# Two-layer gated convolutional mixer with sixteen-expert top-two routed layers

A Trainium2 kernel in raw Bass for eight cores, and a series of changes to it. Each change is traced through the code, then its result is given.

The kernel unrolls two layers over 17 token tiles of 128 rows, grouped into nine blocks. Python generators, resumed by `Run` in order of estimated time, record instructions through `Sched.add`, which takes each one's reads, writes and explicit earlier operations; `runner` then emits one in-order list per engine with semaphore waits. The mixer half passes SBUF tiles and PSUM banks around through `Ring` objects, stores rows to `x1d`, and scatters each token's gate and number into `gd` at its two chosen slots. The expert half streams 48 weight units per layer through the 16 arena slots in `units`, some of them first copied to DRAM as bf16 by `stage_thread`, and scatter-adds gated expert rows into `x1d`. A `fallback` region runs when an expert's count exceeds `CAP`, and `final` normalises the last layer and writes the output.

## The inputs

The reference program's inputs, by name, type and shape, before any split over the cores:

~~~text
x: float32 [2, 8192, 1024]
w_in: float32 [2, 1024, 2048]
b_in: float32 [2, 2048]
v_ln_g: float32 [2, 512]
v_ln_b: float32 [2, 512]
w_spatial: float32 [2, 4, 128, 128]
b_spatial: float32 [2, 4, 128]
conv_w: float32 [2, 31, 512]
conv_b: float32 [2, 512]
gn_g: float32 [2, 512]
gn_b: float32 [2, 512]
w_out: float32 [2, 1024, 1024]
b_out: float32 [2, 1024]
ln1_g: float32 [2, 1024]
ln1_b: float32 [2, 1024]
w_router: float32 [1024, 16]
router_bias: float32 [16]
w_gate: float32 [2, 16, 1024, 512]
w_up: float32 [2, 16, 1024, 512]
w_down: float32 [2, 16, 512, 1024]
ln2_g: float32 [2, 1024]
ln2_b: float32 [2, 1024]
~~~

## The kernel

This version passes the check below. Parts that the changes do not touch are left out, as marked.

~~~python
import numpy as np
import concourse.bass as bass
import concourse.mybir as mybir
from concourse.bass_utils import run_bass_kernel_spmd
from contextlib import ExitStack
F32 = mybir.dt.float32
BF16 = mybir.dt.bfloat16
AF = mybir.ActivationFunctionType
ALU = mybir.AluOpType
AX = mybir.AxisListType
D = 1024
DEPTH = 2
NT = 17
TOK = NT * 128
NE = 16
ALPHA = (2.0 * DEPTH) ** 0.25
EPS = 1e-5
CW = 31
CAP = 384
NSLOT = NE * CAP
BIG = 65536.0
NCORES = 8
I32 = mybir.dt.int32
DT_SIZE = {F32: 4, BF16: 2, I32: 4}
CELL = 256
class Op:
    __slots__ = ("eng", "fn", "deps", "dma", "idx", "sig", "sigval", "sem", "semval", "noinst", "t1", "group")
class Sched:
    ENGS = ("pe", "act", "dve", "pool", "sp")
    NDMA = {"pool": 32, "sp": 24, "act": 8}
    def __init__(self, prefix=""):
        self.prefix = prefix
        self.ops = {e: [] for e in self.ENGS}
        self.cells = {}
        self.dma_n = {q: 0 for q in self.NDMA}
        self.free = {e: 0.0 for e in self.ENGS}
        self.dma_free = 0.0
        self.last = None
    @staticmethod
    def _is_chip(ap):
        return type(ap.tensor).__name__ in ("SBTensorHandle", "PSumTensorHandle")
    def _cells(self, ap):
# ... lines 43 to 80 left out
        return res
    def add(self, eng, fn, reads=(), writes=(), dma=False, extra_deps=(), dur=0.1, nbytes=0, group=None):
        op = Op()
        op.eng, op.fn, op.dma, op.sig = eng, fn, dma, False
# ... lines 85 to 157 left out
    def tails(self):
        out = []
        for eng in self.ENGS:
            real = [o for o in self.ops[eng] if o.fn is not None and not o.dma and not o.noinst]
            if real:
                out.append(real[-1])
            last = {}
            for o in self.ops[eng]:
                if o.dma:
                    last[o.sem] = o
            out.extend(last.values())
        return out
    def make_sems(self, nc, es):
        sems = {}
        for eng in self.ENGS:
            sems[("eng", eng)] = es.enter_context(nc.semaphore(self.prefix + "s_" + eng))
        for q, k in self.NDMA.items():
            for i in range(min(k, self.dma_n[q])):
                sems[("dma", q, i)] = es.enter_context(nc.semaphore("%sd_%s%d" % (self.prefix, q, i)))
        self.sems = sems
        return sems
    def number(self):
        for eng in self.ENGS:
            cnt = 0
            for op in self.ops[eng]:
                if op.sig and not op.dma:
                    cnt += 1
                    op.sigval = cnt
    def emit(self, nc, block):
        block.tensor(self.runner("pe"))
        block.scalar(self.runner("act"))
        block.vector(self.runner("dve"))
        block.gpsimd(self.runner("pool"))
        block.sync(self.runner("sp"))
    def wait_all(self, e, ops):
        for d in ops:
            if d.dma:
                e.wait_ge(self.sems[("dma",) + d.sem], d.semval)
            else:
                e.wait_ge(self.sems[("eng", d.eng)], d.sigval)
    def runner(self, eng):
            lst = self.ops[eng]
            sems = self.sems
            def body(e):
                waited = {}
                for op in lst:
# ... lines 204 to 211 left out
                    if op.dma:
                        key = ("dma",) + op.sem
                        prev = op.semval - 16
                        if prev > 0 and waited.get(key, 0) < prev:
                            e.wait_ge(sems[key], prev)
                            waited[key] = prev
# ... lines 218 to 229 left out
    def __init__(self, ap_f32, words):
        self.base = ap_f32
        self.words = words
        self.off = 0
    def reset(self, off=0):
        self.off = off
    def alloc(self, shape, dtype):
        n = 1
        for s in shape[1:]:
            n *= s
        nbytes = n * DT_SIZE[dtype]
        nbytes = (nbytes + CELL - 1) // CELL * CELL
        w = nbytes // 4
        assert self.off + w <= self.words, ("arena overflow", self.off, w, self.words)
        v = self.base[0:shape[0], self.off:self.off + w]
        self.off += w
        if dtype != F32:
            v = v.bitcast(dtype)
        v = v[:, 0:n]
        if len(shape) == 2:
            return v
        names = "abcdefg"[: len(shape) - 1]
        pat = "p (" + " ".join(names) + ") -> p " + " ".join(names)
        kw = {names[i]: shape[i + 1] for i in range(len(names) - 1)}
        return v.rearrange(pat, **kw)
class Run:
    def __init__(self, S):
        self.S = S
        self.ths = []
        self.now = 0.0
    def spawn(self, gen, t=None):
        self.ths.append([self.now if t is None else t, gen, None])
    def go(self):
        while self.ths:
# ... lines 264 to 278 left out
            except StopIteration:
                self.ths.remove(best)
                continue
            if y is None:
                if self.S.last is not None:
                    best[0] = max(best[0], self.S.last.t1)
            elif callable(y):
# ... lines 286 to 288 left out
class Ring:
    def __init__(self, items):
        self.items = [[0.0, x] for x in items]
    def poll(self):
        return min(t for (t, _) in self.items) if self.items else None
    def get(self):
        yield self.poll
        while not self.items:
            yield self.poll
        it = min(self.items, key=lambda q: q[0])
        self.items.remove(it)
        return it[1]
    def put(self, x, t):
        self.items.append([t, x])
NB = 256
NU = 16
NPRE = 11
STAGED = (4, 5, 7, 8, 10, 11, 13, 14)
UNIT = 8192
ORDER = tuple((q % 4) * 4 + q // 4 for q in range(16))
NJ = CAP // 128
NSEG = NSLOT // 128
def build_program():
    nc = bass.Bass("TRN2", target_bir_lowering=False, dynamic_dma_scratch_size=8192)
    x1b = [nc.dram_tensor("x1b", [TOK, D], BF16).ap()] * DEPTH
    gd = [nc.dram_tensor("gd%d" % l, [NSLOT, 2], F32).ap() for l in range(DEPTH)]
    wst = [[nc.dram_tensor("wst%d_%d" % (l, u), [128, 4096], BF16).ap() for u in range(3 * len(STAGED))] for l in range(DEPTH)]
    x1d = nc.dram_tensor("x1d", [TOK, D], F32).ap()
    dr = {}
    def din(name, shape):
        dr[name] = nc.dram_tensor(name, list(shape), F32, kind="ExternalInput").ap()
        return dr[name]
# ... lines 321 to 343 left out
    out_d = nc.dram_tensor("out", [2048, D], F32, kind="ExternalOutput").ap()
    S = Sched()
    RUN = Run(S)
    AW = 181248 // 4
    blocks = [(0, 1)] + [(1 + 2 * b, 2) for b in range(8)]
    nblk = len(blocks)
    with ExitStack() as es:
        def sb(name, shape, dt):
            return es.enter_context(nc.sbuf_tensor(name, list(shape), dt))
# ... lines 353 to 393 left out
        ps = es.enter_context(nc.psum_tensor("ps", [128, 8, 512], F32))
        A = Arena(arena_t[:, :], AW)
        units = [A.alloc((128, 4096), BF16) for _ in range(NU)]
        moe0 = A.off
        def unit3(u, k):
            return units[u].rearrange("p (k f) -> p k f", k=k)
# ... lines 400 to 428 left out
        ybR = Ring([6, 7])
        def ncols(ap):
            n = 1
            for (_, c) in list(ap.ap)[1:]:
                n *= int(c)
            return n
        def mm(out, lhsT, rhs, start, stop, tp=None):
            d = max(0.06, ncols(rhs) * 0.00047 * (4 if rhs.dtype == F32 else 1))
            if tp is None:
                return S.add("pe", lambda e: e.matmul(out, lhsT, rhs, start=start, stop=stop),
                             reads=[lhsT, rhs], writes=[out], dur=d)
            return S.add("pe", lambda e: e.matmul(out, lhsT, rhs, start=start, stop=stop, tile_position=tp),
                         reads=[lhsT, rhs], writes=[out], dur=d)
        def tr(out, in_, idn):
            return S.add("pe", lambda e: e.transpose(out, in_, idn), reads=[in_, idn], writes=[out],
                         dur=0.24 if in_.dtype == F32 else 0.13)
        tset = [None]
        SETS = {AF.Gelu_apprx_tanh: "g", AF.Tanh: "g", AF.Sqrt: "q", AF.Exp: "e", AF.Silu: "s"}
        def act(out, in_, func, bias=None, scale=None):
            kw = {}
            if bias is not None:
                kw["bias"] = bias
            if scale is not None:
                kw["scale"] = scale
            d = 0.24 + ncols(out) / 1200.0
            st = SETS.get(func)
            if st is not None and st != tset[0]:
                tset[0] = st
                d += 1.3
            return S.add("act", lambda e: e.activation(out=out, in_=in_, func=func, **kw),
                         reads=[in_, bias, scale], writes=[out], dur=d)
        def acc(out, in_, func, bias, accum):
            kw = {} if bias is None else {"bias": bias}
            return S.add("act", lambda e: e.activation(out=out, in_=in_, func=func, accum_out=accum, **kw),
                         reads=[in_, bias], writes=[out, accum], dur=0.34 + ncols(out) / 1000.0)
        def vdur(eng, out, two):
            n = ncols(out)
            if eng == "pool":
                return 0.2 + n * (0.0021 if two else 0.0012)
            return 0.16 + n / 960.0
        def tsc(eng, out, in0, s1, s2, op0, op1=None):
            d = vdur(eng, out, False)
            if op1 is None:
                return S.add(eng, lambda e: e.tensor_scalar(out=out, in0=in0, scalar1=s1, scalar2=None, op0=op0),
                             reads=[in0, s1], writes=[out], dur=d)
            return S.add(eng, lambda e: e.tensor_scalar(out=out, in0=in0, scalar1=s1, scalar2=s2, op0=op0, op1=op1),
                         reads=[in0, s1, s2], writes=[out], dur=d)
        def stt(out, in0, scalar, in1, op0, op1):
            return S.add("dve", lambda e: e.scalar_tensor_tensor(out=out, in0=in0, scalar=scalar, in1=in1, op0=op0, op1=op1),
                         reads=[in0, scalar, in1], writes=[out], dur=vdur("dve", out, True))
        def tt(eng, out, in0, in1, op):
            return S.add(eng, lambda e: e.tensor_tensor(out=out, in0=in0, in1=in1, op=op),
                         reads=[in0, in1], writes=[out], dur=vdur(eng, out, True))
        def cp(eng, out, in_):
            if eng == "act":
                return act(out, in_, AF.Copy)
            return S.add(eng, lambda e: e.tensor_copy(out=out, in_=in_), reads=[in_], writes=[out],
                         dur=vdur(eng, out, False))
        def any_cp(out, in_):
            return cp("act" if S.free["act"] <= S.free["dve"] else "dve", out, in_)
        def red(out, in_, op):
            return S.add("dve", lambda e: e.tensor_reduce(out=out, in_=in_, axis=AX.X, op=op), reads=[in_], writes=[out],
                         dur=0.16 + ncols(in_) / 960.0)
        def recip(out, in_):
            return S.add("dve", lambda e: e.reciprocal(out=out, in_=in_), reads=[in_], writes=[out],
                         dur=0.1 + ncols(in_) / 150.0)
        def dma(q, out, in_, after=(), nbytes=0, group=None):
            return S.add(q, lambda e: e.dma_start(out=out, in_=in_), reads=[in_], writes=[out], dma=True,
                         extra_deps=after, dur=0.6 if q == "pool" else 0.3, nbytes=nbytes, group=group)
        def memset(eng, ap, val):
            return S.add(eng, lambda e: e.memset(ap, val), writes=[ap], dur=0.2)
        def bn_stats(out, in_):
            return S.add("dve", lambda e: e.bn_stats(out=out, in_=in_), reads=[in_], writes=[out],
                         dur=0.1 + ncols(in_) / 860.0)
        def bn_aggr(out, in_):
            return S.add("dve", lambda e: e.bn_aggr(out=out, in_=in_), reads=[in_], writes=[out], dur=0.2)
        def poolpow(out, in_, k):
            return S.add("pool", lambda e: e.tensor_tensor(out=out, in0=in_, in1=mhalf[:, 0:k], op=ALU.pow),
                         reads=[in_, mhalf[:, 0:k]], writes=[out], dur=0.55)
        memset("pool", ident[:, :], 1.0)
        def asel(out, pattern, base, cm):
            S.add("pool", lambda e: e.affine_select(out=out, in_=out, pattern=pattern, compare_op=ALU.is_ge,
                                                    fill=0.0, base=base, channel_multiplier=cm),
                  reads=[out], writes=[out], dur=0.4)
# ... lines 513 to 536 left out
        def set_bound(e):
            bound[0] = e.alloc_register("slot_bound")
            e.reg_mov(bound[0], NSLOT - 1)
            bound[1] = e.alloc_register("token_bound")
            e.reg_mov(bound[1], TOK - 1)
        S.add("pool", set_bound)
        S.ops["pool"][-1].noinst = True
        F = {}
        def T1():
            return S.last.t1 if S.last is not None else RUN.now
        def W(key):
            return lambda: F.get(key)
        def done(key):
            F[key] = T1()
        def params_thread(l):
            P = prm[l]
# ... lines 553 to 583 left out
            yield
            cp("dve", pc[:, 0:32], ps[:, bk, 0:32])
            cp("dve", P["cwc"][:, :], ps[:, bk, 128:252])
            yield
            mm(ps[:, bk, 0:4], cmat[:, :], pc[:, 16:20], True, True)
            yield
            cp("dve", pc[:, 32:36], ps[:, bk, 0:4])
            tsc("dve", pc[:, 36:40], pc[:, 12:16], 0.5, None, ALU.mult)
            tsc("dve", pc[:, 40:48], pc[:, 20:28], 0.5, None, ALU.mult)
            done(("cwc", l))
            yield
            S.add("pool", lambda e, w=wsp: e.affine_select(out=w[:, :, :], in_=w[:, :, :], pattern=[[0, 4], [-1, 128]],
                                                           compare_op=ALU.is_ge, fill=0.0, base=0, channel_multiplier=1),
                  reads=[wsp[:, :, :]], writes=[wsp[:, :, :]], dur=1.0)
            yield
            pb = ps[:, bk, :].rearrange("p (a b) -> p a b", a=4)
            for h in range(4):
                tr(pb[:, h, :], wsp[:, h, :], ident[:, :])
            yield
            cp("dve", P["WmT"][:, :, :], pb)
            cp("dve", WmT32[:, :, :], pb)
            yield
            for h in range(4):
                mm(pb[:, h, :], bcb[:, h * 128:(h + 1) * 128], WmT32[:, h, :], True, False)
                mm(pb[:, h, :], ones_row[0:1, :], bs_row[0:1, h, :], False, True)
            yield
            cp("dve", P["Ch"][:, :, :], pb)
            banks.put(bk, T1())
            yield
            be = "pool" if l == 0 else "dve"
            for half in range(2):
                for r in (0, 32, 64):
                    rf = rowf[:, half * 768:half * 768 + 768]
                    cp(be, rt[:, :], rf)
                    cp("dve", P["brow"][r:r + 1, half * 768:(half + 1) * 768], rt[r:r + 1, :])
                    if r < 64:
                        tt(be, rf, rf, rt[:, :], ALU.subtract)
                    yield
            done(("params", l))
            l1_load(l)
            if l > 0:
                l2_load(l - 1)
        def l2_load(l):
            dma("sp", l2g_bc, l2g_d[l].partition_broadcast(128), nbytes=524288)
            dma("sp", l2b_bc, l2b_d[l].partition_broadcast(128), nbytes=524288)
        def l1_load(l):
            dma("sp", l1g_bc, l1g_d[l].partition_broadcast(128), nbytes=524288)
            dma("sp", l1b_bc, l1b_d[l].partition_broadcast(128), nbytes=524288)
        def uready(l, u):
            return W(("uf", l, u))
        def load_unit(u, src, after=()):
            return dma("pool", units[u].rearrange("p (a b) -> p a b", a=2), src.rearrange("p (a b) -> p a b", a=2),
                       after=after, nbytes=2 << 20)
        def weights_thread(l):
            for (u, src) in ((0, w_in_d[l, 3]), (1, w_in_d[l, 2]), (2, w_in_d[l, 0]), (3, w_in_d[l, 1]),
                             (9, w_out_d[l, 0]), (10, w_out_d[l, 1])):
                if l > 0:
                    yield W(("un", l - 1, u))
                if l == 0 and u == 2:
                    yield (lambda: 0.0 if "early" in F else None)
                load_unit(u, src, F["early"] if l == 0 and u > 1 else ())
                F[("w", l, u)] = T1()
                yield 0.0
        def fill_thread():
            yield 60.0
            for q in range(DEPTH):
                fills.append(dma("act", gd[q].rearrange("(a p) o -> a p o", p=128), gseg[:, :, :], nbytes=49152))
            mm(ps[:, 7, 0:1], utri[:, :], onesb[:, 0:1], True, True)
            cp("dve", pidx[:, :], ps[:, 7, 0:1])
            for bi, (i0, T) in enumerate(blocks):
                for j in range(T):
                    tsc("pool", gab_a[0][:, 2 * bi + j, :, 1], pidx[:, 0:1].to_broadcast([128, 2]), (i0 + j) * 128.0, None, ALU.add)
                yield RUN.now + 3.0
            cp("pool", gab_a[1][:, 2:, :, 1], gab_a[0][:, 2:, :, 1])
            F["fills"] = RUN.now
        def dk_thread(l):
            yield W(("cwc", l))
            if l > 0:
                for u in (5, 6, 7, 8):
                    yield W(("un", l - 1, u))
            cw3 = prm[l]["cwc"][:, :].rearrange("p (k c) -> p k c", c=4)
            for cc in range(4):
                for (k0, k1) in ((0, 16), (16, CW)):
                    nk = k1 - k0
                    tt("pool" if l == 0 and cc == 3 else "dve", Dk[cc][:, k0:k1, :], cmat[:, :].unsqueeze(1).to_broadcast([128, nk, 128]),
                       cw3[:, k0:k1, cc].unsqueeze(2).to_broadcast([128, nk, 128]), ALU.mult)
                    yield
                done(("dk", l, cc))
        def igather(out, idx, src, after):
            return S.add("pool", lambda e: e.indirect_dma_start(
                out=out, out_offset=None, in_=src, in_offset=bass.IndirectOffsetOnAxis(ap=idx, axis=0),
                bounds_check=bound[1], oob_is_err=False), reads=[idx], writes=[out], dma=True, extra_deps=after,
                dur=1.2, nbytes=1 << 18)
        def iscatter_add(dst, idx, in_, after):
            return S.add("pool", lambda e: e.indirect_dma_start(
                out=dst, out_offset=bass.IndirectOffsetOnAxis(ap=idx, axis=0), in_=in_, in_offset=None,
                bounds_check=bound[1], oob_is_err=False, compute_op=ALU.add), reads=[idx, in_], writes=[], dma=True,
                extra_deps=after, dur=1.6, nbytes=3 << 18)
        def iscatter(dst, idx, in_, after, nbytes):
            return S.add("pool", lambda e: e.indirect_dma_start(
                out=dst, out_offset=bass.IndirectOffsetOnAxis(ap=idx, axis=0), in_=in_, in_offset=None,
                bounds_check=bound[0], oob_is_err=False), reads=[idx, in_], writes=[], dma=True, extra_deps=after,
                dur=1.1, nbytes=nbytes)
        junk_t = [None]
        def ln_tile(xt, g_bc, b_bc, eps, split=False, tail=0):
            q = yield from lnq.get()
            st, mv, r = q
            if tail == 2:
                acc(junk_t[0], xt, AF.Identity, None, mv[:, 0:1])
                yield
                tsc("dve", mv[:, 0:1], mv[:, 0:1], 1.0 / D, None, ALU.mult)
                tsc("dve", st[:, 0:1], mv[:, 0:1], -1.0, None, ALU.mult)
                yield
                acc(junk_t[0], xt, AF.Square, st[:, 0:1], mv[:, 1:2])
                yield
                tsc("dve", mv[:, 1:2], mv[:, 1:2], 1.0 / D, eps, ALU.mult, ALU.add)
            else:
                for c in range(2):
                    bn_stats(st[:, 6 * c:6 * c + 6], xt[:, c * 512:(c + 1) * 512])
                yield
                bn_aggr(mv[:, :], st[:, :])
                yield
                tsc("dve", mv[:, 1:2], mv[:, 1:2], eps, None, ALU.add)
            yield
            poolpow(r[:, 0:1], mv[:, 1:2], 1)
            yield
            tsc("dve", r[:, 1:2], mv[:, 0:1], r[:, 0:1], -1.0, ALU.mult, ALU.mult)
            yield
            if split:
                for c in range(2):
                    act(xt[:, c * 512:c * 512 + 512], xt[:, c * 512:c * 512 + 512], AF.Identity, bias=r[:, 1:2], scale=r[:, 0:1])
                lnq.put(q, T1())
                for c in range(2):
                    v = slice(c * 512, c * 512 + 512)
                    tt("dve", xt[:, v], xt[:, v], g_bc[:, v], ALU.mult)
                    tt("dve", xt[:, v], xt[:, v], b_bc[:, v], ALU.add)
                return
            act(xt, xt, AF.Identity, bias=r[:, 1:2], scale=r[:, 0:1])
            lnq.put(q, T1())
            yield
            tt("pool" if S.free["pool"] + 1.4 < S.free["dve"] and not tail else "dve", xt, xt, g_bc, ALU.mult)
            yield
            tt("dve", xt, xt, b_bc, ALU.add)
            yield
        def bc3(a2, k):
            return a2.unsqueeze(2).to_broadcast([128, a2.shape[1], k])
        def bc1(a2, t):
            return a2.unsqueeze(1).to_broadcast([128, t, a2.shape[1]])
        def route_block(l, bi, T, last):
            nx = [0]
            def tmp(n, dt=F32):
                q = nx[0]
                nx[0] += 1
                v = rsc[:, q * 96:q * 96 + 96]
                if dt != F32:
                    v = v.bitcast(dt)
                return v[:, 0:n]
            def t3(a):
                return a.rearrange("p (t e) -> p t e", t=T)
            def g3(a):
                return a.rearrange("p (g e) -> p g e", e=4)
            E, G = T * NE, T * 4
            g0 = 2 * (bi % 6)
            lgv = lg_t[:, g0:g0 + T, :]
            idxs, gab, cov = (q[:, 2 * bi:2 * bi + T] for q in (idxs_a[l], gab_a[l], cov_t))
            mx, sm = tmp(T), tmp(T)
            ex, sc, sel, k1, e1, e2 = tmp(E), tmp(E), tmp(E), tmp(E), tmp(E), tmp(E)
            m1, m2, gk = tmp(G), tmp(G), tmp(G)
            eb = tmp(E, BF16)
# ... lines 753 to 763 left out
            def first_max(m, srcv, eq):
                red(m, g3(srcv), ALU.max)
                tt("dve", g3(k1), g3(srcv), bc3(m, 4), ALU.is_equal)
                tt("dve", g3(k1), g3(k1), bc1(pri[:, :], G), ALU.mult)
                red(gk, g3(k1), ALU.max)
                tt("dve", g3(eq), g3(k1), bc3(gk, 4), ALU.is_equal)
# ... lines 770 to 841 left out
        def mixer(l):
            P = prm[l]
            pcol, WmT, Ch, brow = P["pcol"], P["WmT"], P["Ch"], P["brow"]
            full = [bi for bi in range(nblk) if not (l > 0 and bi == 0)]
            X = {}
            def cols(bi):
                return (96, 32) if bi not in full else (0, 128 * blocks[bi][1])
            def in_tile(bi, j, i):
                xt = yield from xR.get()
                X[i] = xt
                if l == 0:
                    dma("sp", xt, x_d[i * 128:(i + 1) * 128, :], nbytes=1 << 19)
                else:
                    after = [d for g in range(4) for d in y_adds[l - 1][g][-NJ:]]
                    x1_reads[l - 1][i] = dma("sp", xt, x1d[i * 128:(i + 1) * 128, :], after=after, nbytes=1 << 19)
                yield
                if l > 0:
                    yield from ln_tile(xt, l2g_bc, l2b_bc, EPS / ALPHA ** 2)
                xc = yield from xciR.get()
                cp("act", xc, xt)
                yield
                bk = yield from banks.get()
                pt = ps[:, bk, :].bitcast(BF16).rearrange("p (a b) -> p a b", a=8)
                for k in range(8):
                    tr(pt[:, k, :], xc[:, k * 128:(k + 1) * 128], identb[:, :])
                xciR.put(xc, T1())
                yield
                (cp("act", xTb[bi % 2][:, :, j * 128:(j + 1) * 128], pt) if l == 0 and bi < 2 else
                 any_cp(xTb[bi % 2][:, :, j * 128:(j + 1) * 128], pt))
                banks.put(bk, T1())
                done(("xT", l, bi, j))
                if bi not in full:
                    xR.put(xt, T1())
            def x_thread():
                for bi in range(nblk):
                    i0, T = blocks[bi]
                    if bi >= 2:
                        yield W(("pdone", l, bi - 2))
                        yield W(("vdone", l, bi - 2))
                    for j in range(T):
                        RUN.spawn(in_tile(bi, j, i0 + j))
                    yield 0.0
            def x_ready(bi):
                return lambda: (max(F[("xT", l, bi, j)] for j in range(blocks[bi][1]))
                                if all(("xT", l, bi, j) in F for j in range(blocks[bi][1])) else None)
            def h_evict(bi, cc, bk, n, sg):
                hh = hbufs[bi % 2][:, cc, 30:30 + n]
                pg, pa = ps[:, bk, 0:n], ps[:, bk, 256:256 + n]
                act(sg[:, 0:n], pg, AF.Tanh, bias=pcol[:, 36 + cc:37 + cc], scale=0.5)
                yield
                tsc("pool", sg[:, 0:n], sg[:, 0:n], 0.5, 0.5, ALU.mult, ALU.add)
                yield
                stt(hh, pa, pcol[:, 8 + cc:9 + cc], sg[:, 0:n], ALU.add, ALU.mult)
# ... lines 895 to 897 left out
                if bi == 0:
                    tsc("dve", hh, hh, hm[:, 0:1], None, ALU.mult)
                    yield
                if bi + 1 < nblk:
# ... lines 902 to 1042 left out
            def u_evict(bi, f2, bk, n):
                for q in range(2):
                    fc = 2 * f2 + q
                    act(guT[0][:, fc, 0:n], ps[:, bk, q * 256:q * 256 + n], AF.Gelu_apprx_tanh, bias=pcol[:, fc:fc + 1])
                banks.put(bk, T1())
                done(("u", l, bi, f2))
                yield
# ... lines 1050 to 1086 left out
            def o_tile(bi, j, bk):
# ... lines 1088 to 1092 left out
                yield
                yield from ln_tile(xt, l1g_bc, l1b_bc, EPS, bi == nblk - 1)
                x1_stores[l][i] = dma("sp", x1d[i * 128:(i + 1) * 128, :], xt,
                                      after=[x1_reads[l - 1][i]] if l else [], nbytes=1 << 19)
                yield 0.0
                xb = yield from xbR.get()
                def xb_out():
                    cp("act", xb, xt)
                    xb_stores[l].append(dma("sp", x1b[l][i * 128:(i + 1) * 128, :], xb, nbytes=1 << 18))
                    xbR.put(xb, T1())
                if bi < nblk - 1:
                    xb_out()
                x32 = yield from x32R.get()
                for h in range(2):
                    b2 = yield from banks.get()
                    pb = ps[:, b2, :].rearrange("p (a b) -> p a b", a=4)
                    for q in range(4):
                        tr(pb[:, q, :], xt[:, (4 * h + q) * 128:(4 * h + q + 1) * 128], ident[:, :])
                    yield
                    any_cp(x32[:, 4 * h:4 * h + 4, :], pb)
                    banks.put(b2, T1())
                    yield
                if bi == nblk - 1:
                    xb_out()
                xR.put(xt, x1_stores[l][i].t1)
                b2 = yield from banks.get()
                for k in range(8):
                    mm(ps[:, b2, 0:NE], x32[:, k, :], wr[:, k, :], k == 0, k == 7)
                x32R.put(x32, T1())
                yield
                cp("dve", lg_t[:, 2 * (bi % 6) + j, :], ps[:, b2, 0:NE])
                banks.put(b2, T1())
                done(("lg", l, bi, j))
            def b_thread():
                for bi in full:
                    T = blocks[bi][1]
                    y = yT[bi % 2]
                    for pr in range(2):
                        yield W(("gn", l, bi, pr))
                        yield W(("mix", l, bi, pr))
                    for b2 in (bi - 6, bi - 5, bi - 4):
                        if bi >= 6 and b2 in full:
                            yield W(("routed", l, b2))
                    for j in range(T):
                        bk = yield from opair.get()
                        for hf in range(2):
                            for k in range(8):
                                mm(ps[:, bk + hf, :], y[:, k, j * 128:(j + 1) * 128], wo[hf][:, k, :], k == 0, False)
                            mm(ps[:, bk + hf, :], onesb[0:65, :], brow[:, 512 + hf * 512:1024 + hf * 512], False, True)
                            if hf == 0:
                                yield
                        RUN.spawn(o_tile(bi, j, bk), T1())
                        yield
                    done(("bo", l, bi))
                F[("uf", l, 9)] = F[("uf", l, 10)] = F[("bo", l, nblk - 1)]
            def r_thread():
                if l == 0:
                    yield W("fills")
                for bs in ((0,), (1, 2), (3, 4, 5), (6, 7), (8,)):
                    if bs[0] not in full:
                        continue
                    tiles = [(b2, j) for b2 in bs for j in range(blocks[b2][1])]
                    for (b2, j) in tiles:
                        yield W(("lg", l, b2, j))
                    yield from route_block(l, bs[0], len(tiles), bs[-1] == nblk - 1)
                    for b2 in bs:
                        done(("routed", l, b2))
                    for (b2, j) in tiles:
                        for h in range(2):
                            gscat[l].append(iscatter(gd[l], idxs_a[l][:, 2 * b2 + j, h:h + 1],
                                                     gab_a[l][:, 2 * b2 + j, h, :], fills, 1 << 13))
                    yield
                red(flagf[:, :], cnt_a[l][:, :], ALU.max)
                tsc("dve", flag_a[l][:, :], flagf[:, :], float(CAP), None, ALU.is_gt)
                done(("routing", l))
            for th in (x_thread, p_thread, a_thread, v_thread, b_thread, r_thread):
                RUN.spawn(th())
        staged = [{} for _ in range(DEPTH)]
        def usrc(l, u):
            e_, m = divmod(u, 3)
            return (wg_d, wu_d, wd_d)[m][l, ORDER[e_]]
        def stage_thread(l):
            if l == 0:
                yield W("fills")
            yield RUN.now + (20.0 if l == 0 else 60.0)
            n = 0
            for u in range(3 * NE):
                if u // 3 not in STAGED:
                    continue
                staged[l][u] = (wst[l][n], dma("pool", wst[l][n].rearrange("p (a b) -> p a b", a=2),
                                               usrc(l, u).rearrange("p (a b) -> p a b", a=2), nbytes=3 << 20))
                n += 1
                yield RUN.now + 13.0
        def moe(l):
            G = {}
            mixed = W(("go", l))
            def first_rows(u):
                return xd_reads[l][:6] if NPRE <= u < NU else []
            def load_thread():
                for u in range(3 * NE):
                    if u < NU:
                        yield uready(l, u) if u < NPRE else (lambda: RUN.now if len(xd_reads[l]) >= 6 else None)
                    else:
                        yield (lambda u=u: G.get(("read", u - NU)))
                    if u // 3 in STAGED:
                        yield (lambda u=u: RUN.now if u in staged[l] else None)
                        src, op = staged[l][u]
                        dma("sp", units[u % NU], src, after=[op] + first_rows(u), nbytes=1 << 20)
                    else:
                        load_unit(u % NU, usrc(l, u), first_rows(u))
                    G[("u", u)] = T1()
                    yield 0.0
            def s0_thread():
                yield mixed
                for it in xiR.items:
                    memset("dve", it[1], 0.0)
                yield (lambda: G.get("gate"))
# ... lines 1210 to 1218 left out
            def gate_thread():
                yield mixed
                dma("act", gseg[:, :, :], gd[l].rearrange("(a p) o -> a p o", p=128), after=gscat[l], nbytes=49152)
                yield
                bk = yield from banks.get()
                tr(ps[:, bk, 0:NSEG], gseg[:, :, 0], ident[0:NSEG, 0:NSEG])
                tr(ps[:, bk, 128:128 + NSEG], gseg[:, :, 1], ident[0:NSEG, 0:NSEG])
                yield
                cp("dve", tcol[:, :], ps[:, bk, 128:128 + NSEG])
                cp("dve", gcol[:, :], ps[:, bk, 0:NSEG])
                banks.put(bk, T1())
                G["gate"] = T1()
            def s0_tile(e_, j, xi, xg):
                bk = yield from banks.get()
                pt = ps[:, bk, :].bitcast(BF16).rearrange("p (a b) -> p a b", a=8)
                for k in range(8):
                    tr(pt[:, k, :], xi[:, k * 128:(k + 1) * 128], identb[:, :])
                xiR.put(xi, T1())
                yield
                any_cp(xg[:, :, j * 128:(j + 1) * 128], pt)
                banks.put(bk, T1())
                G[("xgt", e_, j)] = T1()
            def s1_evict(e_, fc, bg, bu, h_):
                sg = yield from sbR.get()
                act(sg, ps[:, bg, 0:CAP], AF.Silu)
                banks.put(bg, T1())
                yield
                tt("dve", h_[:, fc, :], sg, ps[:, bu, 0:CAP], ALU.mult)
                banks.put(bu, T1())
                sbR.put(sg, T1())
                G[("h", e_, fc)] = T1()
# ... lines 1250 to 1269 left out
            def s2_evict(e_, j, hf, bk, yo, eng):
                q = ORDER[e_] * NJ + j
                g = gcol[:, q:q + 1]
                dst = yo[:, hf * 512:(hf + 1) * 512]
                if eng == "act":
                    act(dst, ps[:, bk, :], AF.Copy, scale=g)
                else:
                    tsc("dve", dst, ps[:, bk, :], g, None, ALU.mult)
                ybR.put(bk, T1())
                G[("y", e_, j, hf)] = T1()
                yield
            def y_store(e_, j, yo, eng):
                for hf in range(2):
                    yield (lambda hf=hf: G.get(("y", e_, j, hf)))
                q, g = ORDER[e_] * NJ + j, ORDER[e_] // 4
                prev = y_adds[l][g][:len(y_adds[l][g]) - len(y_adds[l][g]) % NJ]
                y_adds[l][g].append(iscatter_add(x1d, tcol[:, q:q + 1], yo,
                                                 prev[-NJ:] if prev else [x1_stores[l][i] for i in x1_stores[l]]))
                yoR.put(yo, T1())
                if sum(len(y_adds[l][a]) for a in range(4)) == NE * NJ:
                    F[("stored", l)] = T1()
# ... lines 1291 to 1312 left out
            def free_thread():
                last = {q % NU: q for q in range(3 * NE)}
                for u in sorted(range(11), key=lambda u: last[u]):
                    yield (lambda u=u: G.get(("read", last[u])))
                    F[("un", l, u)] = G[("read", last[u])]
            def go_thread():
                yield W(("routing", l))
                fallback(l)
                F[("go", l)] = RUN.now
# ... lines 1322 to 1328 left out
        def fallback(l):
            R = Sched("f%d_" % l)
# ... lines 1331 to 1343 left out
            wd_v = fw[2].rearrange("p (k f) -> p k f", k=4)
            def radd(eng, fn, reads, writes, dma=False, after=()):
                return R.add(eng, fn, reads=reads, writes=writes, dma=dma, extra_deps=after)
            def rmm(out, lhsT, rhs, start, stop):
                radd("pe", lambda e: e.matmul(out, lhsT, rhs, start=start, stop=stop), [lhsT, rhs], [out])
            def rdma(q, out, in_, after=()):
                return radd(q, lambda e: e.dma_start(out=out, in_=in_), [in_], [out], dma=True, after=after)
            t0 = 0 if l == 0 else 1
# ... lines 1352 to 1366 left out
            for e_ in range(NE):
                for (w_, src) in zip(fw, (wg_d, wu_d, wd_d)):
                    rdma("pool", w_.rearrange("p (a b) -> p a b", a=2), src[l, e_].rearrange("p (a b) -> p a b", a=2))
                for (c0, n) in fblocks:
# ... lines 1371 to 1380 left out
                    for j in range(n // 128):
# ... lines 1382 to 1391 left out
                        radd("dve", lambda e, o=xt2, a_=ps[:, 4:6, :], s_=cv: e.scalar_tensor_tensor(
                            out=o, in0=a_, scalar=s_, in1=o, op0=ALU.mult, op1=ALU.add),
                            [ps[:, 4:6, :], cv, xt2], [xt2])
                        stored[i] = rdma("sp", x1d[i * 128:(i + 1) * 128, :], xt)
            ends = R.tails()
            for d in ends:
                if not d.dma:
                    d.sig = True
            fl = flag_a[l][0:1, 0:1]
            def hook(eng):
                def fn(e):
                    reg = e.value_load(fl)
                    with e.If(reg > 0):
                        S.wait_all(e, entry)
                        R.runner(eng)(e)
                        R.wait_all(e, ends)
                return fn
            for eng in Sched.ENGS:
                S.add(eng, hook(eng), reads=[fl], writes=[], dur=0.5)
                S.ops[eng][-1].noinst = True
            fb_regions.append(R)
        out_dmas = []
        def final(l):
            A.reset()
            tiles = [A.alloc((128, D), F32) for _ in range(16)]
            junk_t[0] = A.alloc((128, D), F32)
            def tile(bi, j, i):
                xt = tiles[i - 1]
                yield W(("un", l, (i - 1) // 2))
                yield W(("stored", l))
                dma("sp" if j == 0 else "act", xt, x1d[i * 128:(i + 1) * 128, :],
                    after=[d for g in range(4) for d in y_adds[l][g][-NJ:]], nbytes=1 << 19)
                yield
                if i % 2:
                    yield from ln_tile(xt, l2g_bc, l2b_bc, EPS / ALPHA ** 2, tail=1)
                else:
                    yield from ln_tile(xt, l2g_bc, l2b_bc, EPS / ALPHA ** 2, tail=2)
                out_dmas.append(dma("sp", out_d[(i - 1) * 128:i * 128, :], xt, nbytes=1 << 19))
            for bi in range(1, nblk):
                i0, T = blocks[bi]
                for j in range(T):
                    RUN.spawn(tile(bi, j, i0 + j))
        dma("sp", hm[:, :], hm_d)
        dma("sp", wr[:, :, :], wr_d.rearrange("(k p) e -> p k e", p=128), nbytes=65536)
        dma("sp", rb_bc[:, :], rb_d.partition_broadcast(128), nbytes=8192)
        RUN.spawn(params_thread(0))
        RUN.spawn(params_thread(1))
# ... lines 1439 to 1441 left out
        for l in range(DEPTH):
            mixer(l)
            ft = moe(l)
            def next_thread():
                yield W(("go", l))
                RUN.spawn(ft())
                if l + 1 < DEPTH:
                    RUN.spawn(weights_thread(l + 1))
                    RUN.spawn(dk_thread(l + 1))
                else:
                    final(l)
                    yield RUN.now + 150.0
                    l2_load(l)
            RUN.spawn(next_thread())
            RUN.spawn(stage_thread(l))
            RUN.go()
        S.add("sp", None, extra_deps=out_dmas + S.tails())
        S.number()
        S.make_sems(nc, es)
# ... lines 1461 to 1466 left out
_NC = None
def kernel(**inputs):
    global _NC
    if _NC is None:
        _NC = build_program()
    x = np.ascontiguousarray(np.asarray(inputs["x"], dtype=np.float32))
    shared = {k: np.ascontiguousarray(np.asarray(v, dtype=np.float32)) for k, v in inputs.items() if k != "x"}
    def by_rows(w, k, cols):
        lead = w.shape[:-2]
        n = len(lead)
        w = w.reshape(lead + (k, 128, w.shape[-1] // cols, cols))
        w = w.transpose(tuple(range(n)) + (n + 2, n + 1, n, n + 3))
        return np.ascontiguousarray(w.reshape(lead + (w.shape[n], 128, k * cols)))
# ... lines 1480 to 1502 left out
~~~

## The check

Each version is built for the chip and then run in the instruction-level simulator with its race detector on. The run must end, and the outputs must be finite and agree with the reference within bounds. A version can fail by a data race (a PSUM bank conflict among them), a semaphore race, a deadlock, NaN or inf, wrong values, a read of memory that it has not written, or a refusal by the build. The simulator fills memory that was never written with NaN and refuses most reads of bytes that still belong to an earlier tile.

## Change 1, to the kernel above

This one passes the check and is taken as given; a later change starts from it.

~~~diff
--- before.py
+++ after.py
@@ -635,13 +635,13 @@
             return dma("pool", units[u].rearrange("p (a b) -> p a b", a=2), src.rearrange("p (a b) -> p a b", a=2),
                        after=after, nbytes=2 << 20)
         def weights_thread(l):
+            if l == 0:
+                yield (lambda: 0.0 if "early" in F else None)
             for (u, src) in ((0, w_in_d[l, 3]), (1, w_in_d[l, 2]), (2, w_in_d[l, 0]), (3, w_in_d[l, 1]),
                              (9, w_out_d[l, 0]), (10, w_out_d[l, 1])):
                 if l > 0:
                     yield W(("un", l - 1, u))
-                if l == 0 and u == 2:
-                    yield (lambda: 0.0 if "early" in F else None)
-                load_unit(u, src, F["early"] if l == 0 and u > 1 else ())
+                load_unit(u, src, F["early"] if l == 0 else ())
                 F[("w", l, u)] = T1()
                 yield 0.0
         def fill_thread():
@@ -665,7 +665,7 @@
             for cc in range(4):
                 for (k0, k1) in ((0, 16), (16, CW)):
                     nk = k1 - k0
-                    tt("pool" if l == 0 and cc == 3 else "dve", Dk[cc][:, k0:k1, :], cmat[:, :].unsqueeze(1).to_broadcast([128, nk, 128]),
+                    tt("dve", Dk[cc][:, k0:k1, :], cmat[:, :].unsqueeze(1).to_broadcast([128, nk, 128]),
                        cw3[:, k0:k1, cc].unsqueeze(2).to_broadcast([128, nk, 128]), ALU.mult)
                     yield
                 done(("dk", l, cc))
~~~

## Change 2, on top of change 1

~~~diff
--- before.py
+++ after.py
@@ -610,14 +610,13 @@
             cp("dve", P["Ch"][:, :, :], pb)
             banks.put(bk, T1())
             yield
-            be = "pool" if l == 0 else "dve"
             for half in range(2):
                 for r in (0, 32, 64):
                     rf = rowf[:, half * 768:half * 768 + 768]
-                    cp(be, rt[:, :], rf)
+                    cp("dve", rt[:, :], rf)
                     cp("dve", P["brow"][r:r + 1, half * 768:(half + 1) * 768], rt[r:r + 1, :])
                     if r < 64:
-                        tt(be, rf, rf, rt[:, :], ALU.subtract)
+                        tt("dve", rf, rf, rt[:, :], ALU.subtract)
                     yield
             done(("params", l))
             l1_load(l)
@@ -641,7 +640,9 @@
                              (9, w_out_d[l, 0]), (10, w_out_d[l, 1])):
                 if l > 0:
                     yield W(("un", l - 1, u))
-                load_unit(u, src, F["early"] if l == 0 else ())
+                if l == 0 and u == 2:
+                    yield (lambda: 0.0 if "early" in F else None)
+                load_unit(u, src, F["early"] if l == 0 and u > 1 else ())
                 F[("w", l, u)] = T1()
                 yield 0.0
         def fill_thread():
@@ -721,7 +722,7 @@
             act(xt, xt, AF.Identity, bias=r[:, 1:2], scale=r[:, 0:1])
             lnq.put(q, T1())
             yield
-            tt("pool" if S.free["pool"] + 1.4 < S.free["dve"] and not tail else "dve", xt, xt, g_bc, ALU.mult)
+            tt("pool" if S.free["pool"] + 1.4 < S.free["dve"] else "dve", xt, xt, g_bc, ALU.mult)
             yield
             tt("dve", xt, xt, b_bc, ALU.add)
             yield
@@ -866,8 +867,7 @@
                     tr(pt[:, k, :], xc[:, k * 128:(k + 1) * 128], identb[:, :])
                 xciR.put(xc, T1())
                 yield
-                (cp("act", xTb[bi % 2][:, :, j * 128:(j + 1) * 128], pt) if l == 0 and bi < 2 else
-                 any_cp(xTb[bi % 2][:, :, j * 128:(j + 1) * 128], pt))
+                any_cp(xTb[bi % 2][:, :, j * 128:(j + 1) * 128], pt)
                 banks.put(bk, T1())
                 done(("xT", l, bi, j))
                 if bi not in full:
@@ -1148,7 +1148,7 @@
             def r_thread():
                 if l == 0:
                     yield W("fills")
-                for bs in ((0,), (1, 2), (3, 4, 5), (6, 7), (8,)):
+                for bs in ((0,), (1, 2), (3, 4, 5), (6, 7, 8)):
                     if bs[0] not in full:
                         continue
                     tiles = [(b2, j) for b2 in bs for j in range(blocks[b2][1])]
@@ -1197,7 +1197,7 @@
                     if u // 3 in STAGED:
                         yield (lambda u=u: RUN.now if u in staged[l] else None)
                         src, op = staged[l][u]
-                        dma("sp", units[u % NU], src, after=[op] + first_rows(u), nbytes=1 << 20)
+                        dma("sp" if u < 11 else "pool", units[u % NU], src, after=[op] + first_rows(u), nbytes=1 << 20)
                     else:
                         load_unit(u % NU, usrc(l, u), first_rows(u))
                     G[("u", u)] = T1()
@@ -1414,7 +1414,6 @@
         def final(l):
             A.reset()
             tiles = [A.alloc((128, D), F32) for _ in range(16)]
-            junk_t[0] = A.alloc((128, D), F32)
             def tile(bi, j, i):
                 xt = tiles[i - 1]
                 yield W(("un", l, (i - 1) // 2))
@@ -1422,10 +1421,7 @@
                 dma("sp" if j == 0 else "act", xt, x1d[i * 128:(i + 1) * 128, :],
                     after=[d for g in range(4) for d in y_adds[l][g][-NJ:]], nbytes=1 << 19)
                 yield
-                if i % 2:
-                    yield from ln_tile(xt, l2g_bc, l2b_bc, EPS / ALPHA ** 2, tail=1)
-                else:
-                    yield from ln_tile(xt, l2g_bc, l2b_bc, EPS / ALPHA ** 2, tail=2)
+                yield from ln_tile(xt, l2g_bc, l2b_bc, EPS / ALPHA ** 2)
                 out_dmas.append(dma("sp", out_d[(i - 1) * 128:i * 128, :], xt, nbytes=1 << 19))
             for bi in range(1, nblk):
                 i0, T = blocks[bi]
~~~

The change routes blocks 6, 7 and 8 together, issues later staged loads from Pool, drops the `tail` LayerNorm from `final`, lets `units[0:2]` load early, and reassigns several copies and multiplies. Two things are to be checked: whether the six-tile group fits `route_block`'s `lg_t` window and `rsc` slots, and whether Pool's in-order stream can always reach what its staged loads wait for.

Blocks 6, 7 and 8 hold two tiles each, so `route_block` receives `bi` 6 and `T` 6. `g0 = 2 * (bi % 6)` is 0 and `lgv` covers columns 0 to 5; `o_tile` writes `2 * (bi % 6) + j`, which is 0 to 5 for these blocks. Those columns held blocks 0 to 2, and `b_thread` passes block 6 only after each of them in `full` is routed. A slot of `rsc` has 96 words, and `E` is 6 times 16, or 96, as it already was for `(3, 4, 5)`. The group fits.

The first staged expert is 4, so staged units start at 12 and `"sp" if u < 11 else "pool"` always picks Pool. `load_thread` records such a load only after `u in staged[l]` and after six `xd_reads[l]` entries or `G.get(("read", u - NU))`. Every operation waited for is therefore recorded earlier, and `runner` walks each list in recorded order, so no wait points forward and Pool always advances.

The `tail == 2` branch, the only user of `junk_t[0]`, is no longer called.

Verdict: it passes the check.

Result: the version passed the check.

## Change 3, to the kernel above

~~~diff
--- before.py
+++ after.py
@@ -615,7 +615,7 @@
                 for r in (0, 32, 64):
                     rf = rowf[:, half * 768:half * 768 + 768]
                     cp(be, rt[:, :], rf)
-                    cp("dve", P["brow"][r:r + 1, half * 768:(half + 1) * 768], rt[r:r + 1, :])
+                    cp(be, P["brow"][r:r + 1, half * 768:(half + 1) * 768], rt[r:r + 1, :])
                     if r < 64:
                         tt(be, rf, rf, rt[:, :], ALU.subtract)
                     yield
@@ -665,7 +665,7 @@
             for cc in range(4):
                 for (k0, k1) in ((0, 16), (16, CW)):
                     nk = k1 - k0
-                    tt("pool" if l == 0 and cc == 3 else "dve", Dk[cc][:, k0:k1, :], cmat[:, :].unsqueeze(1).to_broadcast([128, nk, 128]),
+                    tt("dve", Dk[cc][:, k0:k1, :], cmat[:, :].unsqueeze(1).to_broadcast([128, nk, 128]),
                        cw3[:, k0:k1, cc].unsqueeze(2).to_broadcast([128, nk, 128]), ALU.mult)
                     yield
                 done(("dk", l, cc))
~~~

The change moves the layer-0 copy of `rt` rows into `brow` to Pool and the layer-0 `Dk[3]` multiply to the Vector engine. Two things are to be checked: whether each Pool copy into `brow` is ordered after the Pool write of `rt` and before its next overwrite, and whether `Dk[3]` is complete before the matmuls that read it.

`rt` reaches partition 64. `cp(be, rt[:, :], rf)` writes it, the Pool copy reads `rt[r:r + 1, :]`, and the next round's `cp` overwrites it. Each pair contains a write of `rt` that `S.add` is given, so both orders hold. `Dk[3]` passes through the same Vector engine `tt` as the other three `Dk[cc]`, ahead of `done(("dk", l, cc))`, and also holds.

What decides is the copy and the `tt(be, rf, rf, rt[:, :], ALU.subtract)` recorded directly behind it. They share only `rt`, and both only read it, so no dependency and no wait joins them. At `r` 0 both start at partition 0 and core 0 serves the shared row twice. At `r` 32 the copy starts at partition 32, which puts core 0 on that block of sixteen, while the subtract starts at partition 0 and gives the block to core 2.

The Trainium skill, "GPSIMD Engine Reference", states that consecutive Pool instructions are no barrier between cores. Core 2 can read the block while core 0 is still reading it, which is a race.

Verdict: it fails with a data race.

Result: the version failed with a data race.

~~~text
RaceCondition: Serialization hazard (Pool instruction with Q7 core 0 reading SBUF partitions 32-47 then Pool instruction with Q7 core 2 reading SBUF partitions 32-47): the earlier instruction is Pool instruction #23 and engine Pool is only synchronized with Pool instructions through #22 when the current instruction issues; two Q7 cores both reading, or both writing, the same 16 SBUF partitions at the same time can corrupt data and hang the Pool engine (seen on trn2 hardware). Make the Pool engine wait for the earlier instruction's completion before it issues the current one.
Earlier instruction:
I-39498 :  PL TensorCopy out=[dt.bfloat16@brow_set+49152:[[1536, 1], [1, 768]]] in=[dt.bfloat16@lnp_set+265216:[[8192, 1], [1, 768]]] 
Current instruction:
[cut]
~~~

## Change 4, on top of change 2

~~~diff
--- before.py
+++ after.py
@@ -303,7 +303,7 @@
 NB = 256
 NU = 16
 NPRE = 11
-STAGED = (4, 5, 7, 8, 10, 11, 13, 14)
+STAGED = (0, 1, 2, 3, 6, 8, 10, 12)
 UNIT = 8192
 ORDER = tuple((q % 4) * 4 + q // 4 for q in range(16))
 NJ = CAP // 128
@@ -457,10 +457,6 @@
                 d += 1.3
             return S.add("act", lambda e: e.activation(out=out, in_=in_, func=func, **kw),
                          reads=[in_, bias, scale], writes=[out], dur=d)
-        def acc(out, in_, func, bias, accum):
-            kw = {} if bias is None else {"bias": bias}
-            return S.add("act", lambda e: e.activation(out=out, in_=in_, func=func, accum_out=accum, **kw),
-                         reads=[in_, bias], writes=[out, accum], dur=0.34 + ncols(out) / 1000.0)
         def vdur(eng, out, two):
             n = ncols(out)
             if eng == "pool":
@@ -640,9 +636,7 @@
                              (9, w_out_d[l, 0]), (10, w_out_d[l, 1])):
                 if l > 0:
                     yield W(("un", l - 1, u))
-                if l == 0 and u == 2:
-                    yield (lambda: 0.0 if "early" in F else None)
-                load_unit(u, src, F["early"] if l == 0 and u > 1 else ())
+                load_unit(u, src, F["early"] if l == 0 else ())
                 F[("w", l, u)] = T1()
                 yield 0.0
         def fill_thread():
@@ -666,7 +660,7 @@
             for cc in range(4):
                 for (k0, k1) in ((0, 16), (16, CW)):
                     nk = k1 - k0
-                    tt("dve", Dk[cc][:, k0:k1, :], cmat[:, :].unsqueeze(1).to_broadcast([128, nk, 128]),
+                    tt("pool" if l == 0 and cc == 3 else "dve", Dk[cc][:, k0:k1, :], cmat[:, :].unsqueeze(1).to_broadcast([128, nk, 128]),
                        cw3[:, k0:k1, cc].unsqueeze(2).to_broadcast([128, nk, 128]), ALU.mult)
                     yield
                 done(("dk", l, cc))
@@ -685,26 +679,15 @@
                 out=dst, out_offset=bass.IndirectOffsetOnAxis(ap=idx, axis=0), in_=in_, in_offset=None,
                 bounds_check=bound[0], oob_is_err=False), reads=[idx, in_], writes=[], dma=True, extra_deps=after,
                 dur=1.1, nbytes=nbytes)
-        junk_t = [None]
-        def ln_tile(xt, g_bc, b_bc, eps, split=False, tail=0):
+        def ln_tile(xt, g_bc, b_bc, eps, split=False):
             q = yield from lnq.get()
             st, mv, r = q
-            if tail == 2:
-                acc(junk_t[0], xt, AF.Identity, None, mv[:, 0:1])
-                yield
-                tsc("dve", mv[:, 0:1], mv[:, 0:1], 1.0 / D, None, ALU.mult)
-                tsc("dve", st[:, 0:1], mv[:, 0:1], -1.0, None, ALU.mult)
-                yield
-                acc(junk_t[0], xt, AF.Square, st[:, 0:1], mv[:, 1:2])
-                yield
-                tsc("dve", mv[:, 1:2], mv[:, 1:2], 1.0 / D, eps, ALU.mult, ALU.add)
-            else:
-                for c in range(2):
-                    bn_stats(st[:, 6 * c:6 * c + 6], xt[:, c * 512:(c + 1) * 512])
-                yield
-                bn_aggr(mv[:, :], st[:, :])
-                yield
-                tsc("dve", mv[:, 1:2], mv[:, 1:2], eps, None, ALU.add)
+            for c in range(2):
+                bn_stats(st[:, 6 * c:6 * c + 6], xt[:, c * 512:(c + 1) * 512])
+            yield
+            bn_aggr(mv[:, :], st[:, :])
+            yield
+            tsc("dve", mv[:, 1:2], mv[:, 1:2], eps, None, ALU.add)
             yield
             poolpow(r[:, 0:1], mv[:, 1:2], 1)
             yield
~~~

The change picks a new `STAGED` set, removes `acc` and the `tail` path, returns the layer-0 `Dk[3]` to Pool, and makes every layer-0 weight load depend on `F["early"]`, dropping the yield at `u == 2`. Two things are to be checked: whether every `staged[l][u]` that `load_thread` awaits is issued independently of `load_thread`, and whether `F["early"]` is set before `weights_thread` first reads it.

`STAGED` still names eight experts, so `wst[l]` has 24 tensors and `n` runs from 0 to 23. `stage_thread` yields on `W("fills")` in layer 0 and otherwise on times only, and `fill_thread` reaches `F["fills"] = RUN.now` through timed yields. Each staging DMA reads `usrc(l, u)` and writes `wst[l][n]`, both in DRAM. No slot of `units` is involved, so no load has to come first, and `after=[op]` holds each load behind its own copy.

The yield at `u == 2` goes. The version it starts from also has `yield (lambda: 0.0 if "early" in F else None)` under `if l == 0:` at the head of `weights_thread`, which the diff does not touch. No `load_unit` is reached before the key exists.

`Dk[3]` is written by two Pool `tt` calls, taps 0 to 15 and 16 to 30. Both take 128 partitions, so each core serves the same partitions in both, and `done(("dk", l, cc))` follows them. The deleted `tail` has no printed caller.

Verdict: it passes the check.

Result: the version passed the check.

## Change 5, to the kernel above

~~~diff
--- before.py
+++ after.py
@@ -615,7 +615,7 @@
                 for r in (0, 32, 64):
                     rf = rowf[:, half * 768:half * 768 + 768]
                     cp(be, rt[:, :], rf)
-                    cp("dve", P["brow"][r:r + 1, half * 768:(half + 1) * 768], rt[r:r + 1, :])
+                    cp(be, P["brow"][r:r + 1, half * 768:(half + 1) * 768], rt[r:r + 1, :])
                     if r < 64:
                         tt(be, rf, rf, rt[:, :], ALU.subtract)
                     yield
~~~

The change moves the layer-0 copy of one `rt` row at a time into `brow` from the Vector engine to Pool. Two things are to be checked: whether the copy reads `rt` only after the preceding Pool write of that row has landed and before the next one, and whether the matmul in `b_thread` that reads `brow` waits for the Pool copies.

The round for `r` 32 records three Pool instructions with no `yield` between them: `cp(be, rt[:, :], rf)` over all rows, the copy of row 32 into `brow`, and `tt(be, rf, rf, rt[:, :], ALU.subtract)`. The first writes `rt`, the second reads it, and the next round's `cp` writes it again, so the lists given to `S.add` order the copy on both sides. In `b_thread`, `mm` lists the `brow` slice as a read and `cp` lists it as a write, so the matmul has a Pool operation to wait for. Both places hold.

The copy and the subtract remain. One writes `brow`, the other writes `rf`, and both only read `rt`, so nothing makes the subtract wait for the copy. The copy starts at partition 32, so core 0 serves it; the subtract starts at partition 0, so the same block of sixteen belongs to core 2. Core 2 has no share of the copy. By the Trainium skill, "GPSIMD Engine Reference", a core starts the next instruction once its own share is done. Two cores then read one block together, a race.

Verdict: it fails with a data race.

Result: the version failed with a data race.

~~~text
RaceCondition: Serialization hazard (Pool instruction with Q7 core 0 reading SBUF partitions 32-47 then Pool instruction with Q7 core 2 reading SBUF partitions 32-47): the earlier instruction is Pool instruction #25 and engine Pool is only synchronized with Pool instructions through #24 when the current instruction issues; two Q7 cores both reading, or both writing, the same 16 SBUF partitions at the same time can corrupt data and hang the Pool engine (seen on trn2 hardware). Make the Pool engine wait for the earlier instruction's completion before it issues the current one.
Earlier instruction:
I-39498 :  PL TensorCopy out=[dt.bfloat16@brow_set+49152:[[1536, 1], [1, 768]]] in=[dt.bfloat16@lnp_set+265216:[[8192, 1], [1, 768]]] 
Current instruction:
[cut]
~~~

## Change 6, on top of change 2

~~~diff
--- before.py
+++ after.py
@@ -1197,7 +1197,7 @@
                     if u // 3 in STAGED:
                         yield (lambda u=u: RUN.now if u in staged[l] else None)
                         src, op = staged[l][u]
-                        dma("sp" if u < 11 else "pool", units[u % NU], src, after=[op] + first_rows(u), nbytes=1 << 20)
+                        dma("sp", units[u % NU], src, after=[op] + first_rows(u), nbytes=1 << 20)
                     else:
                         load_unit(u % NU, usrc(l, u), first_rows(u))
                     G[("u", u)] = T1()
@@ -1414,6 +1414,7 @@
         def final(l):
             A.reset()
             tiles = [A.alloc((128, D), F32) for _ in range(16)]
+            junk_t[0] = A.alloc((128, D), F32)
             def tile(bi, j, i):
                 xt = tiles[i - 1]
                 yield W(("un", l, (i - 1) // 2))
@@ -1421,7 +1422,10 @@
                 dma("sp" if j == 0 else "act", xt, x1d[i * 128:(i + 1) * 128, :],
                     after=[d for g in range(4) for d in y_adds[l][g][-NJ:]], nbytes=1 << 19)
                 yield
-                yield from ln_tile(xt, l2g_bc, l2b_bc, EPS / ALPHA ** 2)
+                if i % 2:
+                    yield from ln_tile(xt, l2g_bc, l2b_bc, EPS / ALPHA ** 2, tail=1)
+                else:
+                    yield from ln_tile(xt, l2g_bc, l2b_bc, EPS / ALPHA ** 2, tail=2)
                 out_dmas.append(dma("sp", out_d[(i - 1) * 128:i * 128, :], xt, nbytes=1 << 19))
             for bi in range(1, nblk):
                 i0, T = blocks[bi]
~~~

The change issues all staged unit loads from `sp` again and restores the `junk_t` buffer and the alternating `tail=1` and `tail=2` LayerNorm in `final`. Two things are to be checked: whether writes to `junk_t[0]` come after the last use of the unit it overlays in the arena, and whether `sp` can always reach what its staged loads wait for.

After `A.reset()`, sixteen tiles of 1024 words fill words 0 to 16383, so `junk_t[0]` takes 16384 to 17407. A unit is 2048 words, which makes this the first half of `units[8]`, last loaded with unit 40, the up weights of expert index 13. `tile` yields on `W(("stored", l))` before its LayerNorm, and `y_store` sets that key only at `NE * NJ`, or 48, scatters. Three of those carry expert 13's rows, which come through its `h_` and so through the matmuls on unit 40. Those reads are recorded first, `acc` names `junk_t[0]` in `writes=[out, accum]`, and the scheduler orders the pair. Nothing reads the junk.

Staged units start at 12. A staged load is recorded only after `u in staged[l]` and after six `xd_reads[l]` entries or `G.get(("read", u - NU))`. All it waits for is therefore recorded earlier, and `runner` emits each list in recorded order, so SP's waits never point forward. The copy is bf16 to bf16, so the queue change involves no cast.

Verdict: it passes the check.

Result: the version passed the check.

## Change 7, on top of change 2

~~~diff
--- before.py
+++ after.py
@@ -303,7 +303,7 @@
 NB = 256
 NU = 16
 NPRE = 11
-STAGED = (4, 5, 7, 8, 10, 11, 13, 14)
+STAGED = (0, 1, 2, 3, 6, 8, 10, 12)
 UNIT = 8192
 ORDER = tuple((q % 4) * 4 + q // 4 for q in range(16))
 NJ = CAP // 128
@@ -457,10 +457,6 @@
                 d += 1.3
             return S.add("act", lambda e: e.activation(out=out, in_=in_, func=func, **kw),
                          reads=[in_, bias, scale], writes=[out], dur=d)
-        def acc(out, in_, func, bias, accum):
-            kw = {} if bias is None else {"bias": bias}
-            return S.add("act", lambda e: e.activation(out=out, in_=in_, func=func, accum_out=accum, **kw),
-                         reads=[in_, bias], writes=[out, accum], dur=0.34 + ncols(out) / 1000.0)
         def vdur(eng, out, two):
             n = ncols(out)
             if eng == "pool":
@@ -640,9 +636,7 @@
                              (9, w_out_d[l, 0]), (10, w_out_d[l, 1])):
                 if l > 0:
                     yield W(("un", l - 1, u))
-                if l == 0 and u == 2:
-                    yield (lambda: 0.0 if "early" in F else None)
-                load_unit(u, src, F["early"] if l == 0 and u > 1 else ())
+                load_unit(u, src, F["early"] if l == 0 else ())
                 F[("w", l, u)] = T1()
                 yield 0.0
         def fill_thread():
@@ -685,26 +679,15 @@
                 out=dst, out_offset=bass.IndirectOffsetOnAxis(ap=idx, axis=0), in_=in_, in_offset=None,
                 bounds_check=bound[0], oob_is_err=False), reads=[idx, in_], writes=[], dma=True, extra_deps=after,
                 dur=1.1, nbytes=nbytes)
-        junk_t = [None]
-        def ln_tile(xt, g_bc, b_bc, eps, split=False, tail=0):
+        def ln_tile(xt, g_bc, b_bc, eps, split=False):
             q = yield from lnq.get()
             st, mv, r = q
-            if tail == 2:
-                acc(junk_t[0], xt, AF.Identity, None, mv[:, 0:1])
-                yield
-                tsc("dve", mv[:, 0:1], mv[:, 0:1], 1.0 / D, None, ALU.mult)
-                tsc("dve", st[:, 0:1], mv[:, 0:1], -1.0, None, ALU.mult)
-                yield
-                acc(junk_t[0], xt, AF.Square, st[:, 0:1], mv[:, 1:2])
-                yield
-                tsc("dve", mv[:, 1:2], mv[:, 1:2], 1.0 / D, eps, ALU.mult, ALU.add)
-            else:
-                for c in range(2):
-                    bn_stats(st[:, 6 * c:6 * c + 6], xt[:, c * 512:(c + 1) * 512])
-                yield
-                bn_aggr(mv[:, :], st[:, :])
-                yield
-                tsc("dve", mv[:, 1:2], mv[:, 1:2], eps, None, ALU.add)
+            for c in range(2):
+                bn_stats(st[:, 6 * c:6 * c + 6], xt[:, c * 512:(c + 1) * 512])
+            yield
+            bn_aggr(mv[:, :], st[:, :])
+            yield
+            tsc("dve", mv[:, 1:2], mv[:, 1:2], eps, None, ALU.add)
             yield
             poolpow(r[:, 0:1], mv[:, 1:2], 1)
             yield
@@ -1120,7 +1103,7 @@
                     mm(ps[:, b2, 0:NE], x32[:, k, :], wr[:, k, :], k == 0, k == 7)
                 x32R.put(x32, T1())
                 yield
-                cp("dve", lg_t[:, 2 * (bi % 6) + j, :], ps[:, b2, 0:NE])
+                cp("dve", lg_t[:, 2 * (bi % 3) + j, :], ps[:, b2, 0:NE])
                 banks.put(b2, T1())
                 done(("lg", l, bi, j))
             def b_thread():
@@ -1130,9 +1113,8 @@
                     for pr in range(2):
                         yield W(("gn", l, bi, pr))
                         yield W(("mix", l, bi, pr))
-                    for b2 in (bi - 6, bi - 5, bi - 4):
-                        if bi >= 6 and b2 in full:
-                            yield W(("routed", l, b2))
+                    if bi - 3 in full:
+                        yield W(("routed", l, bi - 3))
                     for j in range(T):
                         bk = yield from opair.get()
                         for hf in range(2):
~~~

The change picks a new `STAGED` set, removes `acc` and `tail`, drops the yield before `F["early"]`, and has `o_tile` index `lg_t` by `bi % 3` with a matching wait in `b_thread`. Two things are to be checked: whether `F["early"]` exists when `weights_thread` first reads it, and whether `route_block` reads the same `lg_t` columns `o_tile` writes for each group.

`weights_thread` in the version it starts from opens with `yield (lambda: 0.0 if "early" in F else None)` under `if l == 0:`, ahead of the loop. The diff deletes only the second such yield, so `F["early"]` exists at the first `load_unit`, and this place holds.

`o_tile` now writes column `2 * (bi % 3) + j`, and with `j` 0 or 1 no block goes past column 5. `route_block` keeps `g0 = 2 * (bi % 6)` and `lgv = lg_t[:, g0:g0 + T, :]`. Group `(0,)` reads column 0 and group `(1, 2)` reads columns 2 to 5, which blocks 0 to 2 have filled.

`b_thread` then passes blocks 3, 4 and 5 after blocks 0, 1 and 2 are routed, and their logits land in columns 0 to 5. Their group runs with `bi` 3 and `T` 6, so `g0` is 6 and `lgv` covers columns 6 to 11. No printed line writes those columns. Layer 0's third group therefore routes from memory that was never written, while its logits sit six columns lower.

Verdict: it reads memory that it has not written, or goes out of bounds.

Result: the version read memory that it had not written, or went out of bounds.

~~~text
RuntimeError: Attempt to read data for sbuf tensor lg (id: 32) accessed memory that's uninitialized
~~~
